# Moving the expert-routing scratch and the GELU output of the last groups from SBUF into PSUM banks 2 and 3

A Trainium2 kernel in raw Bass, reviewed for correctness before it was run.

## The reference

~~~python
import jax, jax.numpy as jnp
from jax import lax
import numpy as np
D_MODEL = 1024
BATCH = 1
SEQ = 256
DEPTH = 2
N_META = 16
N_A_LAYERS = DEPTH // 2
N_B_LAYERS = DEPTH - N_A_LAYERS
N_HEADS = 8
HEAD_DIM = D_MODEL // N_HEADS
N_KV_HEADS = 2
GROUP = N_HEADS // N_KV_HEADS
ROPE_THETA = 500000.0
IDX_HEADS = 4
IDX_DIM = 64
INDEX_TOPK = 256
Q_BLOCK = 128
PEER_HEADS = 8
PEER_QUERY_DIM = 256
PEER_HALF = PEER_QUERY_DIM // 2
N_KEYS = 128
N_EXPERTS = N_KEYS * N_KEYS
PEER_TOPK = 16
PEER_CHUNK = 128
RMS_EPS = 1e-6
A_Q = N_HEADS * HEAD_DIM
A_K = N_KV_HEADS * HEAD_DIM
A_V = N_KV_HEADS * HEAD_DIM
A_QI = IDX_HEADS * IDX_DIM
A_KI = IDX_DIM
A_WI = IDX_HEADS
A_COLS = A_Q + A_K + A_V + A_QI + A_KI + A_WI
A_SPLITS = [A_Q, A_Q + A_K, A_Q + A_K + A_V, A_Q + A_K + A_V + A_QI, A_Q + A_K + A_V + A_QI + A_KI]
kernel_name = "yoco_dsa_stickbreak_peer_meta"
def rms_norm(x, gain):
    xf = x.astype(jnp.float32)
    y = xf * lax.rsqrt(jnp.mean(xf * xf, axis=-1, keepdims=True) + RMS_EPS)
    return (y * gain.astype(jnp.float32)).astype(x.dtype)
def partial_rope(x, pos):
    d = x.shape[-1]
    r = d // 4
    half = r // 2
    inv = ROPE_THETA ** (-jnp.arange(half, dtype=jnp.float32) * 2.0 / r)
    ang = pos[:, None] * inv[None, :]
    cos = jnp.cos(ang)[None, :, None, :]
    sin = jnp.sin(ang)[None, :, None, :]
    xf = x.astype(jnp.float32)
    x1 = xf[..., :half]
    x2 = xf[..., half:r]
    out = jnp.concatenate([x1 * cos - x2 * sin, x2 * cos + x1 * sin, xf[..., r:]], axis=-1)
    return out.astype(x.dtype)
def to_blocks(a):
    b, t = a.shape[:2]
    a = a.reshape((b, t // Q_BLOCK, Q_BLOCK) + a.shape[2:])
    return jnp.moveaxis(a, 1, 0)
def from_blocks(a):
    a = jnp.moveaxis(a, 0, 1)
    return a.reshape((a.shape[0], a.shape[1] * a.shape[2]) + a.shape[3:])
def dsa_attention(hn, w_in, q_gain, k_gain, w_o, pos, topk):
    b, t, _ = hn.shape
    proj = hn @ w_in
    q, k, v, qi, ki, wi = jnp.split(proj, A_SPLITS, axis=-1)
    q = partial_rope(rms_norm(q.reshape(b, t, N_HEADS, HEAD_DIM), q_gain), pos)
    k = partial_rope(rms_norm(k.reshape(b, t, N_KV_HEADS, HEAD_DIM), k_gain), pos)
    v = v.reshape(b, t, N_KV_HEADS, HEAD_DIM)
    qi = partial_rope(qi.reshape(b, t, IDX_HEADS, IDX_DIM), pos) * (IDX_DIM ** -0.5)
    ki = partial_rope(ki.reshape(b, t, 1, IDX_DIM), pos)[:, :, 0]
    wi = wi * (IDX_HEADS ** -0.5)
    key_pos = jnp.arange(t)
    gather = jax.vmap(lambda a, i: a[i])
    def block(args):
        qb, qib, wib, t0 = args
        qpos = t0 + jnp.arange(Q_BLOCK)
        causal = key_pos[None, :] <= qpos[:, None]
        score = jnp.einsum('bqhd,bsd->bqhs', qib.astype(jnp.float32), ki.astype(jnp.float32))
        score = jnp.einsum('bqhs,bqh->bqs', jax.nn.relu(score), wib.astype(jnp.float32))
        score = jnp.where(causal[None], score, -jnp.inf)
        _, sel = lax.top_k(score, topk)
        valid = sel <= qpos[None, :, None]
        k_sel = gather(k, sel)
        v_sel = gather(v, sel)
        qg = qb.reshape(b, Q_BLOCK, N_KV_HEADS, GROUP, HEAD_DIM)
        logits = jnp.einsum('bqhgd,bqnhd->bqhgn', qg, k_sel).astype(jnp.float32) * (HEAD_DIM ** -0.5)
        logits = jnp.where(valid[:, :, None, None, :], logits, -jnp.inf)
        p = jax.nn.softmax(logits, axis=-1).astype(v.dtype)
        o = jnp.einsum('bqhgn,bqnhd->bqhgd', p, v_sel)
        return o.reshape(b, Q_BLOCK, N_HEADS * HEAD_DIM)
    starts = jnp.arange(t // Q_BLOCK) * Q_BLOCK
    o = lax.map(block, (to_blocks(q), to_blocks(qi), to_blocks(wi), starts))
    return from_blocks(o) @ w_o
def stick_breaking_attention(hn, w_q, w_o, k, v):
    b, t, _ = hn.shape
    q = (hn @ w_q).reshape(b, t, N_KV_HEADS, GROUP, HEAD_DIM)
    key_pos = jnp.arange(t)
    def block(args):
        qb, t0 = args
        qpos = t0 + jnp.arange(Q_BLOCK)
        causal = key_pos[None, :] < qpos[:, None]
        z = jnp.einsum('bqhgd,bshd->bhgqs', qb, k).astype(jnp.float32) * (HEAD_DIM ** -0.5)
        log_keep = jnp.where(causal, jax.nn.log_sigmoid(-z), 0.0)
        between = lax.cumsum(log_keep, axis=4, reverse=True) - log_keep
        a = jnp.where(causal, jnp.exp(jax.nn.log_sigmoid(z) + between), 0.0).astype(v.dtype)
        o = jnp.einsum('bhgqs,bshd->bqhgd', a, v)
        return o.reshape(b, Q_BLOCK, N_HEADS * HEAD_DIM)
    starts = jnp.arange(t // Q_BLOCK) * Q_BLOCK
    o = lax.map(block, (to_blocks(q), starts))
    return from_blocks(o) @ w_o
def peer_ffn(hn, w_q, subkeys, u, v):
    b, t, d = hn.shape
    n = b * t
    xt = hn.reshape(n, d)
    q = (xt @ w_q).reshape(n, PEER_HEADS, 2, PEER_HALF)
    s = jnp.einsum('nhcd,ckd->nhck', q, subkeys).astype(jnp.float32)
    s_top, i_top = lax.top_k(s, PEER_TOPK)
    cand = s_top[:, :, 0, :, None] + s_top[:, :, 1, None, :]
    cand_id = i_top[:, :, 0, :, None] * N_KEYS + i_top[:, :, 1, None, :]
    best, pick = lax.top_k(cand.reshape(n, PEER_HEADS, PEER_TOPK * PEER_TOPK), PEER_TOPK)
    ids = jnp.take_along_axis(cand_id.reshape(n, PEER_HEADS, PEER_TOPK * PEER_TOPK), pick, axis=-1)
    g = jax.nn.softmax(best, axis=-1).astype(hn.dtype)
    n_chunks = n // PEER_CHUNK
    def chunk(args):
        xc, ic, gc = args
        u_sel = u[ic]
        v_sel = v[ic]
        act = jax.nn.gelu(jnp.einsum('cd,ced->ce', xc, u_sel), approximate=False) * gc
        return jnp.einsum('ce,ced->cd', act, v_sel)
    out = lax.map(chunk, (xt.reshape(n_chunks, PEER_CHUNK, d),
                          ids.reshape(n_chunks, PEER_CHUNK, PEER_HEADS * PEER_TOPK),
                          g.reshape(n_chunks, PEER_CHUNK, PEER_HEADS * PEER_TOPK)))
    return out.reshape(b, t, d)
def setup_inputs(seed: int = 0) -> dict:
    key = jax.random.key(seed)
    ks = jax.random.split(key, 20)
    f32 = jnp.float32
    hd = N_HEADS * HEAD_DIM
    def nrm(k, shape, scale):
        return jax.random.normal(k, shape, f32) * scale
    def gain(k, shape):
        return 1.0 + 0.02 * jax.random.normal(k, shape, f32)
    return {
        "x": nrm(ks[0], (BATCH, SEQ, D_MODEL), 1.0),
        "meta_tokens": nrm(ks[1], (N_META, D_MODEL), 1.0),
        "a_norm": gain(ks[2], (N_A_LAYERS, D_MODEL)),
        "a_w_in": nrm(ks[3], (N_A_LAYERS, D_MODEL, A_COLS), D_MODEL ** -0.5),
        "a_q_norm": gain(ks[4], (N_A_LAYERS, HEAD_DIM)),
        "a_k_norm": gain(ks[5], (N_A_LAYERS, HEAD_DIM)),
        "a_w_o": nrm(ks[6], (N_A_LAYERS, hd, D_MODEL), hd ** -0.5),
        "kv_norm": gain(ks[7], (D_MODEL,)),
        "kv_w": nrm(ks[8], (D_MODEL, 2 * N_KV_HEADS * HEAD_DIM), D_MODEL ** -0.5),
        "b_norm": gain(ks[9], (N_B_LAYERS, D_MODEL)),
        "b_w_q": nrm(ks[10], (N_B_LAYERS, D_MODEL, hd), D_MODEL ** -0.5),
        "b_w_o": nrm(ks[11], (N_B_LAYERS, hd, D_MODEL), hd ** -0.5),
        "ffn_norm": gain(ks[12], (DEPTH, D_MODEL)),
        "peer_w_q": nrm(ks[13], (DEPTH, D_MODEL, PEER_HEADS * PEER_QUERY_DIM), D_MODEL ** -0.5),
        "peer_subkeys": nrm(ks[14], (DEPTH, 2, N_KEYS, PEER_HALF), PEER_HALF ** -0.5),
        "peer_u": nrm(ks[15], (DEPTH, N_EXPERTS, D_MODEL), D_MODEL ** -0.5),
        "peer_v": nrm(ks[16], (DEPTH, N_EXPERTS, D_MODEL), 0.1),
    }
def reference(x, meta_tokens, a_norm, a_w_in, a_q_norm, a_k_norm, a_w_o, kv_norm, kv_w,
              b_norm, b_w_q, b_w_o, ffn_norm, peer_w_q, peer_subkeys, peer_u, peer_v):
    b, s, d = x.shape
    t = s + N_META
    t_pad = -(-t // Q_BLOCK) * Q_BLOCK
    h = jnp.concatenate([jnp.broadcast_to(meta_tokens[None].astype(x.dtype), (b, N_META, d)), x], axis=1)
    h = jnp.pad(h, ((0, 0), (0, t_pad - t), (0, 0)))
    pos = jnp.arange(t_pad, dtype=jnp.float32)
    topk = min(INDEX_TOPK, s // 4)
    shared_k = None
    shared_v = None
    for layer in range(DEPTH):
        if layer < N_A_LAYERS:
            h = h + dsa_attention(rms_norm(h, a_norm[layer]), a_w_in[layer], a_q_norm[layer],
                                  a_k_norm[layer], a_w_o[layer], pos, topk)
        else:
            j = layer - N_A_LAYERS
            h = h + stick_breaking_attention(rms_norm(h, b_norm[j]), b_w_q[j], b_w_o[j], shared_k, shared_v)
        h = h + peer_ffn(rms_norm(h, ffn_norm[layer]), peer_w_q[layer], peer_subkeys[layer],
                         peer_u[layer], peer_v[layer])
        if layer == N_A_LAYERS - 1:
            kv = (rms_norm(h, kv_norm) @ kv_w).reshape(b, t_pad, 2 * N_KV_HEADS, HEAD_DIM)
            shared_k, shared_v = jnp.split(kv, 2, axis=2)
    return h[:, N_META:N_META + s]
_drawn_inputs = setup_inputs
def setup_inputs(seed=0):
    import zlib
    import numpy as np
    out = dict(_drawn_inputs(seed))
    spreads = {}
    factors = {'a_q_norm': 8.0, 'a_k_norm': 8.0, 'kv_norm': 4.544, 'b_norm': 8.0, 'ffn_norm': 5.525}
    for name, (base, spread) in spreads.items():
        noise = np.random.default_rng([zlib.crc32(name.encode()), seed]).standard_normal(out[name].shape)
        drawn = base * np.exp(spread * noise) if base else spread * noise
        out[name] = __import__('jax').numpy.asarray(drawn.astype(out[name].dtype))
    for name, factor in factors.items():
        out[name] = (out[name] * factor).astype(out[name].dtype)
    return out
~~~

## The kernel before

This version passed the check below.

Parts that the change does not touch are left out, as marked.

~~~python
from contextlib import ExitStack
import concourse.bass as bass
from concourse import mybir
F32 = mybir.dt.float32
U32 = mybir.dt.uint32
ALU = mybir.AluOpType
ACT = mybir.ActivationFunctionType
AX = mybir.AxisListType
P = 128
D = 1024
KC = D // P
META = 16
TILES = 3
NT = [META, P, P]
OFF = [0, META, META + P]
T = META + 2 * P
KEYS = [META, META + P, T]
HEADS = 8
KV = 2
GROUP = HEADS // KV
IDX_HEADS = 4
TOPK = 64
Q_COLS = HEADS * 128
A_COLS = 1860
EXPERTS = 16384
NKEYS = 128
SEL = 16
GT = 16
SCALE = 128.0 ** -0.5
IDX_SCALE = 1.0 / 16.0
EPS = 1e-6
NEG = -1.0e30
MASKED = -3.0e38
TAKEN = -3.4e38
TAKEN_BELOW = -3.2e38
WB = 6
RING = 8
LAG = 13
TAIL = (9, 11, 13, 15)
XC = META + P
# ... lines 41 to 51 left out
def build(nc, x, meta, a_norm, a_w_in, a_q_norm, a_k_norm, a_w_o, kv_norm, kv_w, b_norm, b_w_q, b_w_o,
# ... lines 53 to 55 left out
    with ExitStack() as ctx:
        def sb(name, cols, dt=F32, rows=P):
            return ctx.enter_context(nc.sbuf_tensor(name, [rows, cols], dt))
        def sem(name):
            return ctx.enter_context(nc.semaphore(name))
        bank = ctx.enter_context(nc.psum_tensor("banks", [P, 8, 512], F32))
# ... lines 62 to 75 left out
        QT = qt_t[:, :].rearrange("p (s m n) -> p s m n", s=2, n=XC)
        qm_t = sb("meta_queries_T", 2 * P)
        QM = qm_t[:, :].rearrange("p (c m) -> p c m", c=2)
# ... lines 79 to 81 left out
        XR = xr_t[:, :].rearrange("p (i d) -> p i d", d=D)
        dg_t = sb("diagonals", 16 * P)
        DG = dg_t[:, :].rearrange("p (k m) -> p k m", m=P)
        l_t = sb("logits", GROUP * T)
        L = l_t[:, :].rearrange("p (h k) -> p h k", k=T)
# ... lines 87 to 89 left out
        SC, WK = e_t[:, 0:T], e_t[:, T:2 * T]
# ... lines 91 to 95 left out
        PT = pt_t[:, :].rearrange("p (j m) -> p j m", m=512)
        TMP = pt_t[:, 0:1280]
# ... lines 98 to 100 left out
        PJ = {1: s_t[:, 0:1920], 0: xr_t[:, 0:1920], 2: re_t[:, 256:2176]}
        PJ = {(i, part): a for i, a in PJ.items() for part in ("x", "k", "qa", "qb")}
        PJ[0, "q"], PJ[2, "q"], PJ[2, "k"] = xr_t[:, 0:Q_COLS], xr_t[:, 2 * D:2 * D + Q_COLS], s_t[:, D:D + 1280]
        PJ = {k: a.rearrange("p (b d) -> p b d", d=P) for k, a in PJ.items()}
        JUNK, JUNKQ, TMPX = DG[:, 0:8, :], DG[:, 8:16, :], dg_t[:, D:D + 160]
        XH = sb("x_norm", D)
        grow = sb("ffn_gain_row", D)
        V_t = sb("values", TILES * 256)
        V = V_t[:, :].rearrange("p (i d) -> p i d", d=256)
# ... lines 110 to 115 left out
        WI = WI_t[:, :].rearrange("p (i h) -> p i h", i=TILES)
        BIAS = sb("bias", T)
        BIAS0 = sb("bias_T0", META)
        LATER = sb("later", T + 1)
        rope_t = sb("rope", TILES * 48)
        RO = rope_t[:, :].rearrange("p (i c) -> p i c", c=48)
# ... lines 122 to 131 left out
        XS = sb("select_tokens", P)
        XSEL = sb("tokens_of_rows", META)
# ... lines 134 to 143 left out
        OH = sb("one_hot", 2 * 256)
        id_f = sb("id_f", 3 * SEL)
        IDS = [sb(f"ids{p}", SEL, U32) for p in range(4)]
        nb0 = sb("minus_best", 1)
        GE = sb("gate_exp", SEL)
        GS = sb("gate_sum", 2)
        GA = [sb(f"gates{p}", SEL) for p in range(4)]
        DOT = [sb(f"dots{p}", SEL) for p in range(2)]
        GL = sb("gelu", SEL)
        AV = [sb(f"activations{p}", SEL) for p in range(2)]
        SSQ = sb("sum_squares", 11)
        MS = sb("mean_squares", 11)
        RT = sb("roots", 11)
        RS = sb("rstd", 11)
# ... lines 158 to 221 left out
        s_best = sem("s_best")
        s_gexp = sem("s_gexp")
        s_ids = sem("s_ids")
        s_dots = sem("s_dots")
        s_gelu = sem("s_gelu")
        s_act = sem("s_act")
        s_DG = sem("s_DG")
        s_vused = sem("s_vused")
# ... lines 230 to 233 left out
        NORM = {("a", 1): 0, ("a", 0): 1, ("a", 2): 2, ("f0", 1): 3, ("f0", 0): 4, ("f0", 2): 5,
                ("b", 0): 6, ("b", 1): 7, ("f1", 1): 8, ("b", 2): 9, ("f1", 2): 10}
        XTC = [2, 4, 6, 8, 10, 12, 14, 18, 20, 24, 26]
        GAIN = {"a": 0, "kv": 1, "b": 2, "f0": 3, "f1": 4}
        PARTS = {p: n + 1 for n, p in enumerate(((1, "x"), (0, "x"), (0, "k"), (1, "k"), (1, "qa"), (1, "qb"),
                                                 (2, "x"), (2, "k"), (2, "q"), (0, "q")))}
        EVICTED = {p: n + 1 for n, p in enumerate(((1, "x"), (0, "x"), (1, "qa"), (1, "qb"), (2, "x"), (2, "q"), (0, "q")))}
        COPIED = {0: 1, 1: 2, 2: 3}
        NORMED = {p: n + 1 for n, p in enumerate(((0, "k"), (1, "k"), (1, "qa"), (1, "qb"), (2, "k"), (2, "q"), (0, "q")))}
        INDEXED = {1: 1, 0: 2, 2: 3}
        TURNED = {p: n + 1 for n, p in enumerate(("x", "k", (1, "qa"), (1, "qb"), (2, "x"), (2, "k"), (2, "q"), (0, "q")))}
        WITH_Q = {(1, "qa"): 1, (1, "qb"): 2, (2, "q"): 3, (0, "q"): 4}
        KEPT = {"x": 1, "k": 2, (2, "x"): 3, (2, "k"): 4}
        ATT = {(0, 1): 0, (0, 0): 1, (0, 2): 2, (1, 1): 3, (1, 2): 4}
        STEPS = {(0, 1): 0, (0, 2): 24, (1, 1): 48, (1, 2): 84}
        WO_FIRST = (0, 1, 4, 5, 2, 3, 6, 7)
        STREAM = [("a_wo", m) for m in WO_FIRST] + [("pq0", m) for m in range(16)] + \
# ... lines 251 to 253 left out
        EVENTS = {}
        for _l, _i in ((0, 1), (0, 2), (1, 1), (1, 2)):
            for _k, _m in ((("pq", 4),) if _l == 0 else (("kv", 2), ("bq", 2), ("pq", 4))):
                for _q in range(_m):
                    EVENTS[_l, _i, _k, _q] = len(EVENTS)
        SCORES = {}
        for _l, _i, _n in ((0, 1, 4), (0, 2, 4), (0, 0, 1), (1, 1, 4), (1, 2, 4)):
            for _q in range(_n):
                SCORES[_l, _i, _q] = len(SCORES)
        WO_CHUNK = {(0, 1): 0, (0, 2): 2, (1, 1): 4, (1, 2): 6}
        PBANK = {(1, "x"): 3, (0, "x"): 7, (0, "k"): 6, (1, "k"): 2, (1, "qa"): 0, (1, "qb"): 1, (2, "x"): 7, (2, "k"): 7,
                 (2, "q"): 6, (0, "q"): 6}
        PCOLS = {"x": (1536, A_COLS), "k": (1024, 1536), "qa": (0, 512), "qb": (512, 1024)}
# ... lines 267 to 273 left out
                return bank[:n, 2 - 2 * g:4 - 2 * g, :].rearrange("p b (t k) -> p (b t) k", k=256)[:, :, :keys]
            return bank[:n, 0:4, :keys]
        def weights_at(l, i, g):
            return XH[:, :].rearrange("p (j m) -> p j m", m=512) if (l, i, g) == (0, 1, 1) else PT
        def logits_at(l, i, g):
            return R4 if (l, i, g) == (0, 1, 1) else L
        PTD = {(0, 1): 0, (0, 2): 2, (1, 1): 4, (1, 2): 6}
        FIN = {(0, 1): 1, (0, 0): 2, (0, 2): 3, (1, 1): 4, (1, 2): 5}
        HEAD_RANGE = {"q": (0, 8), "qa": (0, 4), "qb": (4, 8), "k": (8, 10)}
        def first_block(l, i, kind):
            at = {"wo": 0, "pq": 8} if l == 0 else {"kv": 0, "bq": 4, "wo": 12, "pq": 20}
            return STEPS[l, i] + at[kind]
        GROUPS = ([(0, 1, j) for j in range(8)] + [(0, 0, 0)] + [(0, 2, j) for j in range(8)] +
                  [(1, 1, j) for j in range(8)] + [(1, 2, j) for j in range(8)])
        NG = len(GROUPS)
        ROUTE_STEPS = 9
        ROUTE_AT = {}
        for _m in range(1, NG):
            for _p in range(ROUTE_STEPS):
                _at = (15 if _m == 2 else max(16 * (_m - 1) - 3, 0)) + _p
                ROUTE_AT.setdefault(divmod(_at, 16), []).append((_m, _p))
        ENDS = {7: (0, 1), 8: (0, 0), 16: (0, 2), 24: (1, 1), 32: (1, 2)}
        X_BANKS = ((110, 127, (0, 1), (0, 0, 0)), (131, 143, (0, 0), None), (147, 189, (0, 2), None),
                   (263, 271, (0, 2), (1, 1, 3)), (275, 317, (1, 1), None),
                   (391, 399, (1, 1), (1, 2, 3)), (403, 527, (1, 2), None))
        XP = bank[:, 0:2, :].rearrange("p b n -> p (b n)")
        X_ROWS = {(0, 1): 1, (0, 0): 2, (0, 2): 3, (1, 1): 4, (1, 2): 5}
        def half_work(l, i, g, slots):
            return [(k, name, l, i, g) for k, name in zip(slots, ("logits", "soft_a", "soft_b", "turn", "turned", "pv"))] + \
                ([(slots[2] + 1, "soft_c", l, i, g), (slots[2] + 2, "soft_d", l, i, g)] if l else [])
        def norm_work(k, kind, i):
            return [(k, "norm", kind, i), (k + 1, "xhT", kind, i), (k + 2, "xT", kind, i)]
        def blocks_work(name, what, blocks, slots):
            return [(k, name, *what, m) for m, k in zip(blocks, slots, strict=True)]
        def attention_a():
            wo, pq = ("wo", (0, 2)), ("pq", (0, 2))
            return ([(2, "pj", 2, "q"), (9, "pj", 0, "q")] +
                    [(k, "pick", 2, range(r, r + 1)) for k, r in zip((9, 10, 11, 12), range(4, 8))] +
                    blocks_work("pq", (0, 1), range(4, 8), (10, 11, 12, 13)) + [(14, "scores", 0, 1, 1)] +
                    [(15, "qk_a", 2, "q"), (15, "qk", 2, "q"), (17, "qk_b", 2, "q"), (18, "qkT", 2, "q"), (18, "qk_out", 2, "q"),
                     (17, "qk_a", 0, "q"), (17, "qk", 0, "q"), (19, "qk_b", 0, "q"), (20, "qkT", 0, "q"), (20, "qk_out", 0, "q")] +
                    blocks_work("pq", (0, 1), range(8, 12), (15, 17, 19, 21)) + [(23, "scores", 0, 1, 2)] +
                    half_work(0, 0, 0, (24, 24, 24, 25, 25, 26)) + half_work(0, 0, 1, (27, 27, 27, 28, 28, 29)) +
                    blocks_work("pq", (0, 1), range(12, 16), (24, 26, 28, 29)) + [(30, "scores", 0, 1, 3)] +
                    half_work(0, 2, 0, (31, 31, 33, 35, 37, 38)) + half_work(0, 2, 1, (40, 40, 42, 44, 46, 47)) +
                    blocks_work(*wo, range(0, 4), (48, 51, 53, 56)) + [(58, "res", 0, 2, 0)] +
                    blocks_work(*wo, range(4, 8), (59, 61, 64, 67)) + [(69, "res", 0, 2, 1)] +
                    norm_work(70, "f0", 0) + [(71, "xrow0"), (72, "xrow", 0, 0)] +
                    norm_work(72, "f0", 2) + [(74, "xrow", 0, 2)] +
                    blocks_work(*pq, range(16), (75, 77, 79, 81, 83, 84, 86, 88, 90, 92, 94, 96, 98, 100, 102, 104)) +
                    [(84, "scores", 0, 2, 0), (91, "scores", 0, 2, 1), (98, "scores", 0, 2, 2), (106, "scores", 0, 2, 3),
                     (106, "scores", 0, 0, 0)])
        def attention_b(i):
            wo, pq = ("wo", (1, i)), ("pq", (1, i))
            return ((norm_work(18, "b", 0) if i == 1 else []) + norm_work(20 if i == 1 else 19, "b", i) +
                    blocks_work("kv", (i,), range(0, 4), (24, 26, 28, 30)) +
# ... lines 330 to 333 left out
                    norm_work(89, "f1", i) + [(91, "xrow", 1, i)] +
                    blocks_work(*pq, range(16), (92, 94, 95, 97, 98, 100, 101, 103, 104, 106, 107, 109, 110, 112, 113, 115)) +
                    [(99, "scores", 1, i, 0), (105, "scores", 1, i, 1), (111, "scores", 1, i, 2), (117, "scores", 1, i, 3)])
        work = {}
# ... lines 338 to 441 left out
        def _(act):
            c = Chain(act, s_actc)
            A = act.activation
            def norm(kind, i):
# ... lines 446 to 454 left out
                else:
                    act.wait_ge(s_res, WO_CHUNK[0 if kind == "f0" else 1, i or 2] + 2)
                A(XH[:n, :], hx[:n, i, :], ACT.Square, accum_out=SSQ[:n, k:k + 1]).then_inc(s_ssq, 1)
                act.wait_ge(s_ms, k + 1)
                A(RT[:n, k:k + 1], MS[:n, k:k + 1], ACT.Sqrt).then_inc(s_root, 1)
# ... lines 460 to 507 left out
            def soft(l, i, g):
# ... lines 509 to 511 left out
                if l == 0:
                    z = logits_at(l, i, g)[:n, :, :keys]
                    A(z, z, ACT.Exp).then_inc(s_e2, 1)
                else:
                    c.do(A(E4[:n, :, :keys], E4[:n, :, :keys], ACT.Exp, scale=-1.0))
                    A(E4[:n, :, :keys], E4[:n, :, :keys], ACT.Ln, bias=1.0).then_inc(s_e2, 1)
            def soft_d(l, i, g):
                n, keys, u = NT[i], KEYS[i], 2 * ATT[l, i] + g
                act.wait_ge(s_e3, u - 6 + 1)
                A(L[:n, :, :keys], L[:n, :, :keys], ACT.Exp).then_inc(s_probb, 1)
            def turned(l, i, g):
                n, u = NT[i], 2 * ATT[l, i] + g
# ... lines 524 to 527 left out
            def pv(l, i, g):
                n, u = NT[i], 2 * ATT[l, i] + g
                act.wait_ge(s_pv, u + 1)
                A(oT[i][:, GROUP * g:GROUP * (g + 1), :],
                  bank[:, pv_bank(l, i, g), :GROUP * n].rearrange("p (h n) -> p h n", n=n), ACT.Copy).then_inc(s_oT, 1)
            def pq(l, i, m):
                if m % 4 < 3:
                    return
                q, e, se = m // 4, EVENTS[l, i, "pq", m // 4], SCORES[l, i, m // 4]
                w = XC if (l, i) == (0, 2) else P
                b = 2 + 2 * (e % 2)
                act.wait_ge(s_wbu, first_block(l, i, "pq") + m + 1)
                if se:
                    act.wait_ge(s_s, se - 1)
                if (l, i, q) == (0, 1, 0):
                    A(QT[:, 0, 2:4, 0:P], bank[:, b + 1, 0:2 * P].rearrange("p (m n) -> p m n", n=P), ACT.Copy).then_inc(s_ev, 1)
                    return
                src = bank[:, b:b + 2, 0:2 * w].rearrange("p b (m n) -> p b m n", n=w)
                if w == XC:
                    A(QM[:, :, :].rearrange("p c (h t) -> p h c t", t=META)[:, 2 * q:2 * q + 2], src[:, :, :, 0:META], ACT.Copy)
                A(QT[:, q % 2, :, 0:w].rearrange("p (b m) n -> p b m n", b=2), src, ACT.Copy).then_inc(s_ev, 1)
            def scores(l, i, q):
                se = SCORES[l, i, q]
# ... lines 551 to 564 left out
            def first_head():
                act.wait_ge(s_wbu, first_block(0, 1, "pq") + 2)
                A(QT[:, 0, 0:2, 0:P], bank[:, 2, 0:2 * P].rearrange("p (m n) -> p m n", n=P), ACT.Copy).then_inc(s_h0, 1)
                act.wait_ge(s_h0s, 1)
                act.wait_ge(s_rstd, NORM["f0", 1] + 1)
                A(S0[:, 0, :], bank[:, 1, 0:2 * P], ACT.Copy, scale=RS[:, NORM["f0", 1]:NORM["f0", 1] + 1]).then_inc(s_h0S, 1)
            def kv(i, m):
                if m < 3:
                    return
                e = EVENTS[1, i, "kv", 0]
                act.wait_ge(s_wbu, first_block(1, i, "kv") + 4)
                a, w = (0, META + P) if i == 1 else (META + P, P)
                A(kT[:, :, a:a + w], bank[:, 2:4, :w], ACT.Copy).then_inc(s_ev, 1)
                if i == 1:
                    A(V[:META, 0, :], bank[:META, 5, 0:256], ACT.Copy)
                A(V[:, i, :], bank[:, 4, 0:256], ACT.Copy).then_inc(s_ev, 1)
            def bq(i, m):
                if m % 4 < 3:
                    return
                e = EVENTS[1, i, "bq", m // 4]
                act.wait_ge(s_wbu, first_block(1, i, "bq") + m + 1)
                A(qT[i][:, m - 3:m + 1, :], bank[:, 2 + 2 * (e % 2), :].rearrange("p (h n) -> p h n", n=P), ACT.Copy).then_inc(s_ev, 1)
            gap = {"norm": norm, "qk": qk, "qk_out": qk_out, "soft_a": soft, "soft_d": soft_d, "turned": turned,
                   "pv": pv, "pq": pq, "scores": scores, "kv": kv, "bq": bq, "pj": project}
            act.wait_ge(s_ones, 1)
            A(GE[:, 0:1], ones[:, 0:1], ACT.Sqrt)
            norm("a", 1)
            norm("a", 0)
            project(1, "x")
            project(0, "x")
            norm("a", 2)
            qk(0, "k")
            select(1)
            qk(1, "k")
            project(1, "qa")
            qk(1, "qa")
            project(1, "qb")
            qk_out(1, "qa")
            qk(1, "qb")
            A(GE[:, 0:1], ones[:, 0:1], ACT.Exp)
            project(2, "x")
            qk_out(1, "qb")
            soft(0, 1, 0)
            turned(0, 1, 0)
            soft(0, 1, 1)
            pv(0, 1, 0)
            turned(0, 1, 1)
            pv(0, 1, 1)
            select(2)
            norm("f0", 1)
            def gate_exp(m):
                act.wait_ge(s_best, m + 1)
                A(GE[:, :], best[:, :], ACT.Exp, bias=nb0[:, :], accum_out=GS[:, 0:1]).then_inc(s_gexp, 1)
            def gelu(n, half):
                a = slice(8 * half, 8 * half + 8)
                act.wait_ge(s_dots, 16 * n + 8 * half + 8)
                if n:
                    act.wait_ge(s_act, 2 * n + half - 1)
                A(GL[:, a], DOT[n % 2][:, a], ACT.Gelu).then_inc(s_gelu, 1)
            def x_to_banks(w):
                first, _, (l, i), scores_before = X_BANKS[w]
                act.wait_ge(s_xr, X_ROWS[l, i])
                if scores_before:
                    act.wait_ge(s_S, SCORES[scores_before] + 1)
                else:
                    act.wait_ge(s_dots, X_BANKS[w - 1][1] + 1)
                A(XP, XR[:, i, :], ACT.Copy).then_inc(s_xp, 1)
            def diagonals(n, half):
                act.wait_ge(s_act, 2 * n + half + 1)
                w, own = (P, ident) if GROUPS[n][1] else (META, XSEL)
                for k in range(8 * half, 8 * half + 8):
                    if n and k % 4 == 0:
                        act.wait_ge(s_vused, 16 * (n - 1) + k + 4)
                    A(DG[:, k, :w], own[:, :], ACT.Copy, scale=AV[n % 2][:, k:k + 1]).then_inc(s_DG, 1)
            first_head()
            pq(0, 1, 3)
            project(2, "k")
            scores(0, 1, 0)
            gate_exp(0)
            qk(2, "k")
            act.wait_ge(s_const, 2)
            for n in range(NG + 1):
                if n:
                    gelu(n - 1, 1)
                if n == NG:
                    diagonals(n - 1, 1)
                    break
                for k in range(16):
                    if k == 8:
                        gelu(n, 0)
                    if k == 11:
                        diagonals(n, 0)
# ... lines 657 to 662 left out
                    for m, p in ROUTE_AT.get((n, k), ()):
                        if p == 6:
                            gate_exp(m)
        @block.vector
        def _(dve):
            c = Chain(dve, s_dve)
            tt, ts, stt = dve.tensor_tensor, dve.tensor_scalar, dve.scalar_tensor_tensor
            dve.wait_ge(s_tr, 1)
            dve.tensor_copy(gcol[:, :], bank[:, 0, 0:40]).then_inc(s_setup, 1)
            dve.wait_ge(s_setup, 1)
            def inverse_root(dst, ms, root, tmp):
                c.do(dve.reciprocal(dst, root))
                c.do(tt(tmp, ms, dst, ALU.mult))
                c.do(tt(tmp, tmp, dst, ALU.mult))
                c.do(ts(tmp, tmp, -0.5, 1.5, ALU.mult, ALU.add))
                return tt(dst, dst, tmp, ALU.mult)
            def norm(kind, i):
                k, n = NORM[kind, i], NT[i]
                dve.wait_ge(s_ssq, k + 1)
                ts(MS[:n, k:k + 1], SSQ[:n, k:k + 1], 1.0 / D, EPS, ALU.mult, ALU.add).then_inc(s_ms, 1)
                dve.wait_ge(s_root, k + 1)
                inverse_root(RS[:n, k:k + 1], MS[:n, k:k + 1], RT[:n, k:k + 1], nt_[:n, 0:1]).then_inc(s_rstd, 1)
            def xt(kind, i):
                k, n = NORM[kind, i], NT[i]
                o = META if i else 0
                if kind == "a":
                    outs = [("a", xT if i == 1 else xT2)]
                elif kind == "b":
                    outs = [("kv", xT2)] + ([("b", xT)] if i else [])
                else:
                    outs = [(kind, xT)]
                for hf in range(2):
                    dve.wait_ge(s_xhT, 2 * k + hf + 1)
                    src = bank[:, 4 + hf, :4 * n].rearrange("p (c n) -> p c n", n=n)
                    for gain, dst in outs:
                        a = GAIN[gain] * 8 + 4 * hf
                        tt(dst[:, 4 * hf:4 * hf + 4, o:o + n], src,
                           gcol[:, a:a + 4].unsqueeze(2).broadcast_to([P, 4, n]), ALU.mult).then_inc(s_xT, 1)
            def xrow(l, i):
                n = NT[i]
                dve.wait_ge(s_grow, 16 * (l + 1))
                if i == 0:
                    dve.wait_ge(s_xr0, 1)
                    tt(XR[:, 0, :], bank[:, 0:2, :].rearrange("p b n -> p (b n)"), grow[:, :], ALU.mult).then_inc(s_xr, 1)
                    return
                dve.wait_ge(s_xh, NORM[("f0", "f1")[l], i] + 1)
                tt(XR[:, i, :], XH[:, :], grow[:, :], ALU.mult).then_inc(s_xr, 1)
            def rotate(view, i, hd, at, heads, tmp=TMP):
                n = NT[i]
# ... lines 712 to 715 left out
                t = [tmp[:n, m * w:(m + 1) * w].rearrange("p (h d) -> p h d", d=hd) for m in range(4)]
                tt(t[0], a, cos, ALU.mult)
                tt(t[1], b, sin, ALU.mult)
                tt(t[2], b, cos, ALU.mult)
                c.do(tt(t[3], a, sin, ALU.mult))
                tt(a, t[0], t[1], ALU.subtract)
                return tt(b, t[2], t[3], ALU.add)
            def project(i):
# ... lines 724 to 733 left out
            def qk(i, part, half=0):
# ... lines 735 to 744 left out
                if half == 1:
                    ts(ms, ms, 1.0 / P, EPS, ALU.mult, ALU.add).then_inc(s_hms, 1)
                    return
                if p > 1:
# ... lines 749 to 755 left out
                if half == 0:
                    ts(ms, ms, 1.0 / P, EPS, ALU.mult, ALU.add).then_inc(s_hms, 1)
                dve.wait_ge(s_hroot, p)
                c.do(inverse_root(rs, ms, rt, tmp))
# ... lines 760 to 783 left out
            def select(i, rounds=range(TOPK // 8)):
# ... lines 785 to 795 left out
                if rounds[-1] == TOPK // 8 - 1:
                    c.do(ts(BIAS[:n, :keys], SC[:n, :keys], TAKEN_BELOW, NEG, ALU.is_gt, ALU.mult))
                    c.do(tt(BIAS[:n, :keys], BIAS[:n, :keys], later(i, 0), ALU.min))
            def turned(l, i, g):
                n, u = NT[i], 2 * ATT[l, i] + g
# ... lines 801 to 806 left out
            def soft_a(l, i, g):
# ... lines 808 to 811 left out
                if l == 0:
                    bias = BIAS[:n, :keys] if i else BIAS0[:n, :]
                    stt(z, logit_banks(l, i, g), SCALE, bias.unsqueeze(1).broadcast_to([n, GROUP, keys]),
                        ALU.mult, ALU.add).then_inc(s_zread, 1)
                    dve.wait_ge(s_zread, u + 1)
                    c.do(dve.reduce_max(red[:n, r:r + 4], z, AX.X))
                    tt(z, z, red[:n, r:r + 4].unsqueeze(2).broadcast_to([n, GROUP, keys]), ALU.subtract).then_inc(s_e1, 1)
                else:
                    ts(z, logit_banks(l, i, g), SCALE, None, ALU.mult).then_inc(s_zread, 1)
                    dve.wait_ge(s_zread, u + 1)
                    stt(E4[:n, :, :keys], z, -1.0, z, ALU.mult, ALU.max).then_inc(s_e1, 1)
            def soft_b(l, i, g):
# ... lines 824 to 827 left out
                if l == 0:
                    c.do(dve.reduce_sum(red[:n, r + 4:r + 8], z, AX.X))
                    c.do(dve.reciprocal(red[:n, r + 8:r + 12], red[:n, r + 4:r + 8]))
                    tt(z, z, red[:n, r + 8:r + 12].unsqueeze(2).broadcast_to([n, GROUP, keys]), ALU.mult).then_inc(s_prob, 1)
                    return
                e = E4[:n, :, :keys]
# ... lines 834 to 843 left out
            def soft_d(l, i, g):
# ... lines 845 to 847 left out
                c.need()
                c.do(tt(z, z, cs, ALU.subtract))
                tt(z, z, mask, ALU.min).then_inc(s_e3, 1)
            def res(l, i, m):
                q = WO_CHUNK[l, i] + m
                dve.wait_ge(s_wo, q + 1)
                d = slice(512 * m, 512 * m + 512)
                if (l, i) == (0, 2):
                    tt(hx[:META, 0, d], hx[:META, 0, d], bank[:META, 4, :], ALU.add)
                tt(hx[:, i, d], hx[:, i, d], bank[:, 3 + 2 * m, :], ALU.add).then_inc(s_res, 1)
            gap = {"norm": norm, "xT": xt, "qk_a": qk_a, "qk_b": qk_b, "pick": select, "soft_a": soft_a, "soft_b": soft_b, "soft_c": soft_c, "soft_d": soft_d,
                   "turned": turned, "res": res,
# ... lines 860 to 868 left out
            norm("a", 2)
            index_out(1)
            project(0)
            qk(0, "k")
            dve.wait_ge(s_const, 2)
            select(1)
            project(1)
            qk(1, "k")
            xt("a", 2)
            qk(1, "qa")
            k_out(1)
            qk(1, "qb")
            for g in range(2):
                soft_a(0, 1, g)
                soft_b(0, 1, g)
            index(2)
            turned(0, 1, 1)
            index_out(2)
            select(2, range(0, 4))
            res(0, 1, 0)
            res(0, 1, 1)
            xt("f0", 1)
            norm("f0", 1)
            xrow(0, 1)
            def route(m, p):
                l, i, j = GROUPS[m]
                s0 = S0[:, j if i else 8, :]
                if p:
                    c.need()
                if p == 0:
                    if m:
                        dve.wait_ge(s_S, SCORES[l, i, j // 2] + 1)
                    else:
                        dve.wait_ge(s_h0S, 1)
                    for h in range(2):
                        ins = dve.max(top[:, 16 * h:16 * h + 8], s0[:, P * h:P * h + P])
                    c.mark(ins)
                elif p == 1:
                    for h in range(2):
                        s, t = slice(P * h, P * h + P), slice(16 * h, 16 * h + 8)
                        dve.max_index(top_i[:, t], top[:, t], s0[:, s])
                        ins = dve.match_replace(S1[:, s], top[:, t], s0[:, s], TAKEN)
                    c.mark(ins)
                elif p == 2:
                    for h in range(2):
                        ins = dve.max(top[:, 16 * h + 8:16 * h + 16], S1[:, P * h:P * h + P])
                    c.mark(ins)
                elif p == 3:
                    for h in range(2):
                        s, t = slice(P * h, P * h + P), slice(16 * h + 8, 16 * h + 16)
                        dve.max_index(top_i[:, t], top[:, t], S1[:, s])
                    a = top[:, 0:16].unsqueeze(2).broadcast_to([P, 16, 16])
                    b = top[:, 16:32].unsqueeze(1).broadcast_to([P, 16, 16])
                    c.mark(tt(cand[:, :].rearrange("p (a b) -> p a b", b=16), a, b, ALU.add))
                elif p == 4:
                    c.do(dve.max(best[:, 0:8], cand[:, :]))
                    dve.max_index(pick[:, 0:8], best[:, 0:8], cand[:, :])
                    c.mark(dve.match_replace(cand2[:, :], best[:, 0:8], cand[:, :], TAKEN))
                elif p == 5:
                    c.do(dve.max(best[:, 8:16], cand2[:, :]))
                    dve.max_index(pick[:, 8:16], best[:, 8:16], cand2[:, :])
                    ts(nb0[:, :], best[:, 0:1], -1.0, None, ALU.mult).then_inc(s_best, 1)
                elif p == 6:
                    dve.wait_ge(s_best, m + 1)
                    ts(pick_a[:, 0:16], pick[:, :], 4, None, ALU.logical_shift_right)
                    ts(pick_a[:, 16:32], pick[:, :], 15, None, ALU.bitwise_and)
                    c.do(dve.tensor_copy(top_f[:, :], top_i[:, :]))
                    c.mark(dve.tensor_copy(pick_f[:, :], pick_a[:, :]))
                elif p == 7:
                    oh = OH[:, :].rearrange("p (k a) -> p k a", a=16)
                    c.do(tt(oh, pick_f[:, :].unsqueeze(2).broadcast_to([P, 32, 16]),
                            iota16[:, :].unsqueeze(1).broadcast_to([P, 32, 16]), ALU.is_equal))
                    for h in range(2):
                        ins = tt(oh[:, 16 * h:16 * h + 16, :], oh[:, 16 * h:16 * h + 16, :],
                                 top_f[:, 16 * h:16 * h + 16].unsqueeze(1).broadcast_to([P, 16, 16]), ALU.mult)
                    c.mark(ins)
                else:
                    c.do(dve.reduce_sum(id_f[:, 0:32], OH[:, :].rearrange("p (k a) -> p k a", a=16), AX.X))
                    c.do(stt(id_f[:, 32:48], id_f[:, 0:16], float(NKEYS), id_f[:, 16:32], ALU.mult, ALU.add))
                    if m >= 4:
                        dve.wait_ge(s_vused, 16 * (m - 3))
                    ts(IDS[m % 4][:, :], id_f[:, 32:48], float(EXPERTS * l), None, ALU.add).then_inc(s_ids, 1)
                    dve.wait_ge(s_gexp, m + 1)
                    c.do(dve.reciprocal(GS[:, 1:2], GS[:, 0:1]))
                    c.do(ts(GA[m % 4][:, :], GE[:, :], GS[:, 1:2], None, ALU.mult))
            def weigh(n, half):
                a = slice(8 * half, 8 * half + 8)
                dve.wait_ge(s_gelu, 2 * n + half + 1)
                if n >= 2:
                    dve.wait_ge(s_DG, 16 * (n - 2) + 8 * half + 8)
                tt(AV[n % 2][:, a], GL[:, a], GA[n % 4][:, a], ALU.mult).then_inc(s_act, 1)
            def fin(n):
                l, i = ENDS[n]
                dve.wait_ge(s_vused, 16 * n + 16 - (len(TAIL) if n == NG - 1 else 0))
                tt(hx[:NT[i], i, :], hx[:NT[i], i, :], bank[:NT[i], 6:8, :].rearrange("p b n -> p (b n)"), ALU.add).then_inc(s_fin, 1)
            for p in range(ROUTE_STEPS):
                route(0, p)
            qk(2, "k")
            k_out(2)
            for n in range(NG):
                for k in range(16):
                    slot, x_row = k % RING, XR[:, GROUPS[n][1], :]
                    for w, (first, last, _, _) in enumerate(X_BANKS):
                        if first == 16 * n + k:
                            dve.wait_ge(s_xp, w + 1)
                        if first <= 16 * n + k <= last:
                            x_row = XP
                    dve.wait_ge(s_ld[slot], 16 * (2 * n + k // RING + 1))
                    if 16 * n + k:
                        dve.wait_ge(s_dots, 16 * n + k)
                    stt(ring[:, slot, :], ring[:, slot, :], 1.0, x_row, ALU.mult, ALU.mult,
                        accum_out=DOT[n % 2][:, k:k + 1]).then_inc(s_dots, 1)
                    if n and k == 2:
                        weigh(n - 1, 1)
                    if k == 10:
                        weigh(n, 0)
                    if k == 14 and n - 1 in ENDS:
                        fin(n - 1)
# ... lines 987 to 989 left out
            weigh(NG - 1, 1)
            dve.wait_ge(s_act, 2 * NG)
            for k in TAIL:
                slot = RING + k % RING
                dve.wait_ge(s_ld[slot], 16 * (2 * NG - 2 + k // RING + 1))
                c.do(stt(hx[:, 2, :], ring[:, slot, :], AV[(NG - 1) % 2][:, k:k + 1], hx[:, 2, :], ALU.mult, ALU.add))
            fin(NG - 1)
        @block.tensor
        def _(pe):
# ... lines 999 to 1020 left out
            def project(i, part, chunks=range(KC)):
                n, b = NT[i], PBANK[i, part]
                src, o = (xT, META) if i == 1 else (xT2, META if i else 0)
                if chunks[0] == 0:
                    pe.wait_ge(s_xT, XTC[NORM["a", i]])
                    if (i, part) == (1, "k"):
                        pe.wait_ge(s_qkd, KEPT["x"])
                    elif part in ("qa", "qb"):
                        pe.wait_ge(s_relu, 1)
                    elif (i, part) == (2, "x"):
                        pe.wait_ge(s_pj, EVICTED[0, "x"])
                    elif (i, part) == (2, "k"):
                        pe.wait_ge(s_pj, EVICTED[2, "x"])
                    elif (i, part) == (2, "q"):
                        pe.wait_ge(s_relu, 2)
                        pe.wait_ge(s_pjd, COPIED[2])
                    elif (i, part) == (0, "q"):
                        pe.wait_ge(s_pj, EVICTED[2, "q"])
                for cc in chunks:
# ... lines 1040 to 1096 left out
            def logits(l, i, g):
# ... lines 1098 to 1107 left out
                if l == 1 and g == 0:
                    pe.wait_ge(s_ev, EVENTS[1, i, "bq", 1] + 1)
                    pe.wait_ge(s_S, SCORES[(0, 0, 0) if i == 1 else (1, 1, 3)] + 1)
                    pe.wait_ge(s_dots, X_BANKS[2 if i == 1 else 4][1] + 1)
# ... lines 1112 to 1140 left out
            def two_banks(e):
                if e >= 2:
                    pe.wait_ge(s_ev, e - 1)
                return 2 + 2 * (e % 2)
            def wo(l, i, m):
# ... lines 1146 to 1160 left out
                if m % 4 == 3:
                    pe.wait_ge(s_wbu, b + 1)
                    pe.sem_inc(s_wo, 1)
            def pq(l, i, m):
                o, w = (0, META + P) if (l, i) == (0, 2) else (META, P)
                b, e = first_block(l, i, "pq") + m, EVENTS[l, i, "pq", m // 4]
# ... lines 1167 to 1186 left out
            def scores(l, i, q):
# ... lines 1188 to 1190 left out
                if se == 2:
                    pe.wait_ge(s_qk, WITH_Q[0, "q"])
                pe.wait_ge(s_ev, EVENTS[l, i or 2, "pq", q if i else 3] + 1)
                for k in range(2 if se == 0 else 0, 4 if i else 2):
                    qs = QM[:, k, :] if i == 0 else QT[:, q % 2, k, :][:, META:XC] if (l, i) == (0, 2) else QT[:, q % 2, k, 0:P]
# ... lines 1196 to 1309 left out
_INS = ["x", "meta_tokens", "a_norm", "a_w_in", "a_q_norm", "a_k_norm", "a_w_o", "kv_norm", "kv_w", "b_norm",
# ... lines 1311 to 1320 left out
def kernel(**inputs):
# ... lines 1322 to 1327 left out
    for name in _INS + ["rope"]:
        a = _rope_table() if name == "rope" else _np.ascontiguousarray(inputs[name])
        arrays[f"in_{name}_dram"] = a
        args.append(nc.dram_tensor(f"in_{name}_dram", a.shape, _mybir.dt.from_np(a.dtype), kind="ExternalInput").ap())
    args.append(nc.dram_tensor("out_0_dram", (1, 2 * P, D), F32, kind="ExternalOutput").ap())
# ... lines 1333 to 1336 left out
~~~

## The change

For the last groups of layer 1, PSUM banks 2 and 3 are no longer needed by the query projection. The change places the routing temporaries (`S1`, `cand`, `cand2`, `top_f`, `pick_a`, `pick_f`), the gate exponentials and the GELU output there. A named tuple chooses SBUF or bank views by group number, and one wait on `s_ev` at the first banked group makes sure the banks have been evicted. The arithmetic and the schedule are left as they were.

~~~diff
--- before.py
+++ after.py
@@ -1,4 +1,5 @@
+from collections import namedtuple
 from contextlib import ExitStack
 import concourse.bass as bass
 from concourse import mybir
 F32 = mybir.dt.float32
@@ -297,8 +298,16 @@
                    (263, 271, (0, 2), (1, 1, 3)), (275, 317, (1, 1), None),
                    (391, 399, (1, 1), (1, 2, 3)), (403, 527, (1, 2), None))
         XP = bank[:, 0:2, :].rearrange("p b n -> p (b n)")
         X_ROWS = {(0, 1): 1, (0, 0): 2, (0, 2): 3, (1, 1): 4, (1, 2): 5}
+        Picks = namedtuple("Picks", "S1 cand cand2 top_f pick_a pick_f gate_exp")
+        IN_SBUF = Picks(S1, cand, cand2, top_f, pick_a, pick_f, GE)
+        IN_BANK = Picks(bank[:, 3, 0:256], bank[:, 3, 256:512], bank[:, 3, 0:256], bank[:, 2, 0:32],
+                        bank[:, 2, 32:64].bitcast(U32), bank[:, 2, 64:96], bank[:, 2, 96:112])
+        GL_BANK = bank[:, 2, 112:128]
+        BANK_ROUTE, BANK_GELU = 26, 25
+        def picks(m):
+            return IN_BANK if m >= BANK_ROUTE else IN_SBUF
         def half_work(l, i, g, slots):
             return [(k, name, l, i, g) for k, name in zip(slots, ("logits", "soft_a", "soft_b", "turn", "turned", "pv"))] + \
                 ([(slots[2] + 1, "soft_c", l, i, g), (slots[2] + 2, "soft_d", l, i, g)] if l else [])
         def norm_work(k, kind, i):
@@ -613,15 +622,16 @@
             select(2)
             norm("f0", 1)
             def gate_exp(m):
                 act.wait_ge(s_best, m + 1)
-                A(GE[:, :], best[:, :], ACT.Exp, bias=nb0[:, :], accum_out=GS[:, 0:1]).then_inc(s_gexp, 1)
+                A(picks(m).gate_exp[:, :], best[:, :], ACT.Exp, bias=nb0[:, :], accum_out=GS[:, 0:1]).then_inc(s_gexp, 1)
             def gelu(n, half):
                 a = slice(8 * half, 8 * half + 8)
                 act.wait_ge(s_dots, 16 * n + 8 * half + 8)
                 if n:
                     act.wait_ge(s_act, 2 * n + half - 1)
-                A(GL[:, a], DOT[n % 2][:, a], ACT.Gelu).then_inc(s_gelu, 1)
+                to = GL_BANK if n >= BANK_GELU else GL
+                A(to[:, a], DOT[n % 2][:, a], ACT.Gelu).then_inc(s_gelu, 1)
             def x_to_banks(w):
                 first, _, (l, i), scores_before = X_BANKS[w]
                 act.wait_ge(s_xr, X_ROWS[l, i])
                 if scores_before:
@@ -892,10 +902,13 @@
             xrow(0, 1)
             def route(m, p):
                 l, i, j = GROUPS[m]
                 s0 = S0[:, j if i else 8, :]
+                S1, cand, cand2, top_f, pick_a, pick_f, gate = picks(m)
                 if p:
                     c.need()
+                elif m == BANK_ROUTE:
+                    dve.wait_ge(s_ev, EVENTS[1, 2, "pq", 2] + 1)
                 if p == 0:
                     if m:
                         dve.wait_ge(s_S, SCORES[l, i, j // 2] + 1)
                     else:
@@ -949,15 +962,16 @@
                         dve.wait_ge(s_vused, 16 * (m - 3))
                     ts(IDS[m % 4][:, :], id_f[:, 32:48], float(EXPERTS * l), None, ALU.add).then_inc(s_ids, 1)
                     dve.wait_ge(s_gexp, m + 1)
                     c.do(dve.reciprocal(GS[:, 1:2], GS[:, 0:1]))
-                    c.do(ts(GA[m % 4][:, :], GE[:, :], GS[:, 1:2], None, ALU.mult))
+                    c.do(ts(GA[m % 4][:, :], gate[:, :], GS[:, 1:2], None, ALU.mult))
             def weigh(n, half):
                 a = slice(8 * half, 8 * half + 8)
                 dve.wait_ge(s_gelu, 2 * n + half + 1)
                 if n >= 2:
                     dve.wait_ge(s_DG, 16 * (n - 2) + 8 * half + 8)
-                tt(AV[n % 2][:, a], GL[:, a], GA[n % 4][:, a], ALU.mult).then_inc(s_act, 1)
+                gelu = GL_BANK if n >= BANK_GELU else GL
+                tt(AV[n % 2][:, a], gelu[:, a], GA[n % 4][:, a], ALU.mult).then_inc(s_act, 1)
             def fin(n):
                 l, i = ENDS[n]
                 dve.wait_ge(s_vused, 16 * n + 16 - (len(TAIL) if n == NG - 1 else 0))
                 tt(hx[:NT[i], i, :], hx[:NT[i], i, :], bank[:NT[i], 6:8, :].rearrange("p b n -> p (b n)"), ALU.add).then_inc(s_fin, 1)
~~~

## The check

The check is the build for the chip, then a run in the instruction-level simulator with its race detector on. The run must end, and the outputs must be finite and agree with the reference within bounds. The ways it can end:

A. it passes
B. a data race: two accesses to the same memory (SBUF, PSUM or DRAM) that nothing orders, a PSUM bank conflict among them
C. a semaphore race: a wait that different increments can meet, or an increment or clear that is not ordered with a wait and can change what the wait sees
D. deadlock or hang: instructions wait on each other for ever, whether the build finds the cycle, the simulator stops, or the run times out
E. NaN or inf turns up in an output or on the way
F. wrong values: finite, but they differ from the reference by more than the check allows
G. a read of memory that was never written or still holds another tile's data, or an access out of bounds
H. the build refuses the kernel: no space, an operand or instruction that the hardware rules do not allow, or a check of the builder such as low-precision accumulation
I. the chip stops the program with an error

## The review, before the run

**When the banks become free.** `GROUPS` gives n = 25..32 to (1,2), and `NG` is 33. `EVENTS` numbers the (1,2) "pq" events 20..23. With `2 + 2 * (e % 2)`, events 20 and 22 use banks 2–3, and events 21 and 23 use banks 4–5. The last PE write and ACT read of banks 2–3 is therefore event 22. `dve.wait_ge(s_ev, EVENTS[1, 2, "pq", 2] + 1)` waits for 23, and only ACT increments `s_ev`, in order. Route 26 starts at step 16·25−3 = 397, and ACT reaches that eviction well before. No deadlock, and no PE overlap in the visible code. `XP` is banks 0–1 and the value sums read by `fin` are banks 6–7.

**Bank 3, DVE only.** `S1` and `cand2` share columns 0:256. `S1` is last read in p=3, and p=4 begins with `c.need()` on the later `cand` add. `cand2` is read in p=5, and p=6 waits on `s_best`. Safe.

**GELU in bank 2.**
- `gelu(n, 0)` waits for `s_dots` 16n+8. Route n+1 has p=3..8 at k=0..5 of group n, and p=8 ends in `c.do`, so the route's bank 2 accesses are finished. DVE next touches bank 2 in `weigh(n, 0)`, behind `s_gelu`.
- `gelu(n, 1)` follows `diagonals(n, 0)`, whose `s_act` wait covers `weigh(n, 0)`. While it writes, DVE can be in route steps p=2..4, which touch only bank 3. `weigh(n, 1)` waits on `s_gelu`.
- The switch at n=25 is the same in writer and reader. Safe.

**Gate exponentials in bank 2: the least trusted place.**
- For m ≥ 26, `gate_exp(m)` makes ACT write `bank[:, 2, 96:112]`. It starts on `act.wait_ge(s_best, m + 1)`.
- DVE route p=6 starts on the same condition, `dve.wait_ge(s_best, m + 1)`. It writes `pick_a` (32:64), `top_f` (0:32) and `pick_f` (64:96), and reads `pick_a`, all in bank 2. p=7 then reads `pick_f` and `top_f` there.
- DVE first waits for ACT's exponential at `dve.wait_ge(s_gexp, m + 1)`, in p=8 after all of that.
- For m=26, p=5 is at step 402, p=6 at 403 and p=7 at 404. ACT's `gate_exp` is also placed at step 403. Once `s_best` reaches 27, nothing orders the ACT write against p=6 or p=7.

The bytes are disjoint, but the bank and all four quadrants are the same. The Trainium skill's PSUM page says that two different engines in one bank and quadrant at once collide even on disjoint columns, and that synchronisation must be by bank and quadrant. In the old version `GE` and the picks were separate SBUF tensors, so this overlap was harmless. The one dot between p=5 and p=6 is not an ordering edge, and other ACT work can delay `gate_exp` into p=6 or p=7. The pattern repeats for m=26..32.

**Reuse of the gate columns.** p=8 reads `gate` after `s_gexp` and closes with `c.do`. The next `gate_exp` needs a later `s_best`. Safe.

**Operands.** All PSUM writes are 4-byte. Each DVE tensor instruction has at most one PSUM tensor input: `tt(oh, pick_f, iota16)`, `tt(oh, oh, top_f)`, `tt(AV, gelu, GA)`. The match instructions take their eight values from SBUF. GpSimd and DMA touch none of the new views. The columns fit: 0:128 of bank 2 and 0:512 of bank 3. The `bitcast(U32)` keeps the width.

**Uninitialised reads and numerics.** Every view is written in its own group before it is read. The values stay fp32 or uint32, so results would match if timing were no issue.

The remaining doubt is whether the detector checks whole banks or only bytes.

A 0.15, B 0.74, C 0.01, D 0.01, E 0.01, F 0.02, G 0.02, H 0.03, I 0.01

Forecast: B

## The result

The version failed with a data race.

~~~text
PsumBankConflict: PSUM bank conflict (core 0): DVE WRITE(banks) and the earlier Activation WRITE(banks) both use PSUM bank 2, partitions 0-31, and nothing orders them: the earlier instruction is Activation instruction #655 and engine DVE is only synchronized with Activation instructions through #646. Two engines may not access one 2048-byte PSUM bank within the same 32-partition quadrant at the same time, reads included and whether or not their bytes overlap (here partitions 0-127 on Activation and 0-127 on DVE): the bank is one single-ported RAM per partition and the hardware does not arbitrate. On trn2 the NEFF runs to completion and NRT reports TRAINIUM_NC_ERROR_TYPE_PSUM_COLLISION (NRT_EXEC_COMPLETED_WITH_ERR, code 1004), a colliding read can return corrupted data and a colliding Activation or DVE write is mostly dropped; measured for every pairing of a PE write, an Activation read or write and a DVE read or write in one block, clean across quadrants and across banks. Order the two with a semaphore wait, or put them on different banks. (neuron-cc's scheduler fences such pairs, in a pass concourse does not run; Tile serializes the accesses to each PSUM bank.)
Prior Instruction I-5745 : ACT Activation wait:S[s_best]>=27 out=[dt.float32@banks_set+1120:[[4096, 128], [1, 16]], dt.float32@gate_sum_set:[[2, 128], [1, 1]]] in=[dt.float32@best_set:[[16, 128], [1, 16]], dt.float32@minus_best_set:[[1, 128], [1, 1]], 1, 0] func=ActivationFunctionType.Exp  update:S[s_gexp]++1
Current Instruction I-9361 : DVE TensorScalarPtr wait:S[s_best]>=27 out=[dt.uint32@banks_set+1056:[[4096, 128], [1, 16]]] in=[dt.uint32@pick_set:[[16, 128], [1, 16]], 4] op0=AluOpType.logical_shift_right reverse0=False op1=AluOpType.bypass reverse1=False apply_transpose=False is_tensor_scalar_addr=False is_scalar_tensor_tensor=False is_tensor_tensor_scan=False negate_second_output=False 
~~~

## The repair

A later version passed the same check. Against the failing version:

~~~diff
--- before.py
+++ after.py
@@ -296,20 +296,20 @@
         ENDS = {7: (0, 1), 8: (0, 0), 16: (0, 2), 24: (1, 1), 32: (1, 2)}
         X_BANKS = ((110, 127, (0, 1), (0, 0, 0)), (131, 143, (0, 0), None), (147, 189, (0, 2), None),
                    (263, 271, (0, 2), (1, 1, 3)), (275, 317, (1, 1), None),
                    (391, 399, (1, 1), (1, 2, 3)), (403, 527, (1, 2), None))
         XP = bank[:, 0:2, :].rearrange("p b n -> p (b n)")
         X_ROWS = {(0, 1): 1, (0, 0): 2, (0, 2): 3, (1, 1): 4, (1, 2): 5}
         Picks = namedtuple("Picks", "S1 cand cand2 top_f pick_a pick_f gate_exp")
         IN_SBUF = Picks(S1, cand, cand2, top_f, pick_a, pick_f, GE)
         IN_BANK = Picks(bank[:, 3, 0:256], bank[:, 3, 256:512], bank[:, 3, 0:256], bank[:, 2, 0:32],
-                        bank[:, 2, 32:64].bitcast(U32), bank[:, 2, 64:96], bank[:, 2, 96:112])
-        GL_BANK = bank[:, 2, 112:128]
+                        bank[:, 2, 32:64].bitcast(U32), bank[:, 2, 64:96], bank[:, 5, 0:16])
+        GL_BANK = bank[:, 4, 0:16]
         BANK_ROUTE, BANK_GELU = 26, 25
         def picks(m):
             return IN_BANK if m >= BANK_ROUTE else IN_SBUF
         def half_work(l, i, g, slots):
             return [(k, name, l, i, g) for k, name in zip(slots, ("logits", "soft_a", "soft_b", "turn", "turned", "pv"))] + \
                 ([(slots[2] + 1, "soft_c", l, i, g), (slots[2] + 2, "soft_d", l, i, g)] if l else [])
         def norm_work(k, kind, i):
             return [(k, "norm", kind, i), (k + 1, "xhT", kind, i), (k + 2, "xT", kind, i)]
         def blocks_work(name, what, blocks, slots):
@@ -901,19 +901,19 @@
             norm("f0", 1)
             xrow(0, 1)
             def route(m, p):
                 l, i, j = GROUPS[m]
                 s0 = S0[:, j if i else 8, :]
                 S1, cand, cand2, top_f, pick_a, pick_f, gate = picks(m)
                 if p:
                     c.need()
                 elif m == BANK_ROUTE:
-                    dve.wait_ge(s_ev, EVENTS[1, 2, "pq", 2] + 1)
+                    dve.wait_ge(s_ev, EVENTS[1, 2, "pq", 3] + 1)
                 if p == 0:
                     if m:
                         dve.wait_ge(s_S, SCORES[l, i, j // 2] + 1)
                     else:
                         dve.wait_ge(s_h0S, 1)
                     for h in range(2):
                         ins = dve.max(top[:, 16 * h:16 * h + 8], s0[:, P * h:P * h + P])
                     c.mark(ins)
                 elif p == 1:
~~~

## Which parts matter

Each of these was run through the same check:

- only the part of the repair at lines 305 to 306 (from `bank[:, 2, 32:64].bitcast(U32), bank[:, 2, 64:96], bank[:, 2, 96:112])`) of the failing version: passed the check
- only the part of the repair at lines 910 to 910 (from `dve.wait_ge(s_ev, EVENTS[1, 2, "pq", 2] + 1)`) of the failing version: failed with a data race, as before

## Why

**The fault.** The change gives ACT and DVE scratch in the same PSUM bank with no edge between some of the accesses. For m ≥ 26, `gate_exp` is `bank[:, 2, 96:112]`, which ACT writes. `top_f`, `pick_a` and `pick_f` are columns 0:32, 32:64 and 64:96 of the same bank, which DVE writes and reads.

**Decoding the message.** Bank 2 starts at element 2·512 = 1024 of `banks`.

- The Activation output at `banks_set+1120` is column 96. With `func=ActivationFunctionType.Exp` and `gate_sum_set` as accumulator, it is `gate_exp`.
- The DVE output at `banks_set+1056` is column 32. With `logical_shift_right` by 4 on `pick_set`, it is the first `ts` of route step p=6.
- Both carry `wait:S[s_best]>=27`. The code writes `m + 1`, so m = 26, the first group in `IN_BANK`.

**Order of events.** In step p=5 the DVE `ts(nb0...)` raises `s_best` to 27. That one increment releases both ACT's `gate_exp(26)` and DVE's p=6.

DVE first waits for ACT's exponential at `dve.wait_ge(s_gexp, m + 1)`, in p=8. By then p=6 and p=7 have already used bank 2. Hence "nothing orders them": the writer is Activation instruction #655 and DVE is synchronized only through #646. The bytes are disjoint, but the rule goes by bank and 32-partition quadrant.

Before the change these were separate SBUF tensors, so the overlap of ACT and DVE was harmless. The code has the same pattern for every m from 26 to 32; the message shows m = 26 only.

**What the repair does.** The part at lines 305 to 306 passes alone. It moves `gate_exp` to `bank[:, 5, 0:16]` and `GL_BANK` to `bank[:, 4, 0:16]`.

- In the routing scratch, banks 2 and 3 are then DVE's alone.
- Bank 5 is written by ACT and read by DVE behind `s_gexp`. It is rewritten only after a later `s_best`.
- Bank 4 is written by ACT and read by DVE behind `s_gelu`.

This is a cure and does not merely silence the checker. The exponential may still run beside p=6 and p=7, but it now does so in a different bank.

The changed wait, `EVENTS[1, 2, "pq", 3] + 1`, fails alone with a data race as before. It has nothing to do with this fault: it orders DVE after a query eviction, not after the exponential. Since the move passes without it, the check does not need it. The code suggests why. The first users of banks 4 and 5 in the new role are ACT writes, behind ACT's `s_s` wait for the last scores, which PE computes after its `s_ev` wait for the last `pq` eviction, and DVE reads follow `s_gelu` and `s_gexp`.

**Not settled.** The two moves were run only together, so no run shows whether `GL_BANK` also had to leave bank 2. By the visible waits it did not: `gelu(n, 0)` starts after dot 16n+8, past route p=8 at k=5, and `weigh(n - 1, 1)` at k=2 takes `s_gelu` before p=6 at k=3. Moving the `s_gexp` wait ahead of p=6 might also remove the report, at the price of a DVE stall; not run.

## On a chip

Yes, it could do harm. The Trainium skill's PSUM page reports that overlapping ACT and DVE accesses to one bank and quadrant raise the collision error even on disjoint columns, with colliding writes mostly dropped (a write that met only a read landed intact) and colliding reads mostly wrong; the tool message warns of the same dropped writes and corrupted reads and gives status 1004. Whether the two accesses meet in time on a chip was not run, but no code prevents it.

## The review in hindsight

The review named the cause and the letter. The deciding step was writing down both waits side by side: `act.wait_ge(s_best, m + 1)` for the exponential and `dve.wait_ge(s_best, m + 1)` for p=6. It then looked for the first DVE wait on ACT's result and found it only in p=8.

It also refused to accept disjoint columns as separation, and refused to count the dot placed between p=5 and p=6 as an ordering edge. The tool reported one of the pairs it named, the exponential against p=6, at m = 26.

Its one open doubt, whether the detector goes by whole banks or only by bytes, is answered by the message. Its finding that the GELU columns in bank 2 were safe is neither confirmed nor refuted, because the repair moved them together with the gate columns.

## What to carry to other kernels

When scratch moves from SBUF to PSUM, redo the ordering by bank and 32-partition quadrant, not by bytes: two engines that could run freely in separate SBUF tensors can collide once their scratch shares a bank and quadrant. For each bank, list the engines that touch it and find the semaphore edge between every cross-engine pair of accesses, reads included; two instructions on different engines released by the same increment are not ordered with each other by it. Giving each engine's concurrent scratch its own bank passed the check here, while a wait on a different event alone did not.
